# A change to a kernel

A Trainium2 kernel in Tile. Each change is traced through the code before it is run; then its result is given, and at the end why.

## The inputs

From the reference program:

~~~python
D_MODEL = 1024
BATCH = 1
SEQ = 1024
DEPTH = 2
HEAD_DIM = 64
A_Q_HEADS = 8
A_KV_HEADS = 2
A_GROUP = A_Q_HEADS // A_KV_HEADS
WINDOW = 128
BLOCK = 128
B_HEADS = 8
A_WIDTH = A_Q_HEADS * HEAD_DIM
A_KV_WIDTH = A_KV_HEADS * HEAD_DIM
B_WIDTH = B_HEADS * HEAD_DIM
ATTN_WIDTH = A_WIDTH + B_WIDTH
ATTN_SPLITS = (A_WIDTH, A_KV_WIDTH, A_KV_WIDTH, B_WIDTH, B_WIDTH, B_WIDTH, B_HEADS, ATTN_WIDTH)
ATTN_IN = sum(ATTN_SPLITS)
REL_BUCKETS = 32
REL_MAX_EXACT = 16
REL_MAX_DIST = 128
LRU_WIDTH = D_MODEL
LRU_BLOCKS = 8
LRU_BLOCK_W = LRU_WIDTH // LRU_BLOCKS
CONV_WIDTH = 4
LRU_C = 8.0
N_ATTN_LAYERS = (DEPTH + 1) // 2
N_LRU_LAYERS = DEPTH // 2
EPS = 1e-6
kernel_name = "hybrid_swa_fox_rglru_adaln"
_drawn_inputs = setup_inputs
def setup_inputs(seed: int = 0) -> dict:
    key = jax.random.key(seed)
    ks = jax.random.split(key, 22)
    nrm = lambda k, shape, s: jax.random.normal(k, shape, jnp.float32) * s
    a0 = jax.random.uniform(ks[19], (N_LRU_LAYERS, LRU_WIDTH), jnp.float32, 0.9, 0.999) ** (1.0 / LRU_C)
    return {
        "x": nrm(ks[0], (BATCH, SEQ, D_MODEL), 1.0),
        "c": nrm(ks[1], (BATCH, D_MODEL), 1.0),
        "rel_bias": nrm(ks[2], (REL_BUCKETS, A_Q_HEADS), 0.2),
        "norm_g": 1.0 + nrm(ks[3], (DEPTH, D_MODEL), 0.05),
        "ada_w": nrm(ks[4], (DEPTH, D_MODEL, 3 * D_MODEL), 0.3 * D_MODEL ** -0.5),
        "ada_b": nrm(ks[5], (DEPTH, 3 * D_MODEL), 0.02),
        "attn_w_in": nrm(ks[6], (N_ATTN_LAYERS, D_MODEL, ATTN_IN), D_MODEL ** -0.5),
        "attn_sinks": nrm(ks[7], (N_ATTN_LAYERS, A_Q_HEADS), 0.5),
        "attn_b_f": jax.random.uniform(ks[8], (N_ATTN_LAYERS, B_HEADS), jnp.float32, 1.0, 4.0),
        "attn_w_out": nrm(ks[9], (N_ATTN_LAYERS, ATTN_WIDTH, D_MODEL), ATTN_WIDTH ** -0.5),
        "lru_w_in": nrm(ks[10], (N_LRU_LAYERS, D_MODEL, 2 * LRU_WIDTH), D_MODEL ** -0.5),
        "lru_conv_w": nrm(ks[11], (N_LRU_LAYERS, CONV_WIDTH, LRU_WIDTH), CONV_WIDTH ** -0.5),
        "lru_conv_b": nrm(ks[12], (N_LRU_LAYERS, LRU_WIDTH), 0.02),
        "lru_w_a": nrm(ks[13], (N_LRU_LAYERS, LRU_BLOCKS, LRU_BLOCK_W, LRU_BLOCK_W), LRU_BLOCK_W ** -0.5),
        "lru_b_a": nrm(ks[14], (N_LRU_LAYERS, LRU_WIDTH), 0.02),
        "lru_w_x": nrm(ks[15], (N_LRU_LAYERS, LRU_BLOCKS, LRU_BLOCK_W, LRU_BLOCK_W), LRU_BLOCK_W ** -0.5),
        "lru_b_x": nrm(ks[16], (N_LRU_LAYERS, LRU_WIDTH), 0.02),
        "lru_lambda": jnp.log(a0) - jnp.log1p(-a0),
        "lru_w_out": nrm(ks[17], (N_LRU_LAYERS, LRU_WIDTH, D_MODEL), LRU_WIDTH ** -0.5),
        "final_g": 1.0 + nrm(ks[18], (D_MODEL,), 0.05),
    }
def setup_inputs(seed=0):
    import zlib
    import numpy as np
    out = dict(_drawn_inputs(seed))
    spreads = {}
    factors = {'rel_bias': 8.0,
     'norm_g': 7.075,
     'ada_b': 2.854,
     'attn_sinks': 200.0,
     'attn_b_f': 3.761,
     'lru_conv_b': 4.899,
     'lru_b_a': 42.905,
     'lru_b_x': 36.412}
    for name, (base, spread) in spreads.items():
        noise = np.random.default_rng([zlib.crc32(name.encode()), seed]).standard_normal(out[name].shape)
        drawn = base * np.exp(spread * noise) if base else spread * noise
        out[name] = __import__('jax').numpy.asarray(drawn.astype(out[name].dtype))
    for name, factor in factors.items():
        out[name] = (out[name] * factor).astype(out[name].dtype)
    return out
~~~

## The kernel

This version passes the check below. Parts that the changes do not touch are left out, as marked.

~~~python
import collections
import math
from contextlib import ExitStack, contextmanager
import numpy as np
import concourse.bass as bass
import concourse.tile as tile
from concourse import mybir
from concourse.masks import make_identity
from concourse._compat import with_exitstack
F32 = mybir.dt.float32
F32R = mybir.dt.float32r
AF = mybir.ActivationFunctionType
ALU = mybir.AluOpType
PSUM = bass.MemoryType.PSUM
WARM = 6
EARLY = 12
NS = 5
# ... lines 18 to 24 stand in the diff
KT = D // P
HALF = 512
NB = S // P
BIG = 3.0e38
EPS = 1e-6
C_C, C_G0, C_G1, C_FG = 0, 8, 16, 24
C_AB0, C_AB1 = 32, 56
C_CW, C_CB, C_BA, C_BX, C_LAM = 80, 112, 120, 128, 136
NCOL = 144
T_AK, T_AQ, T_GATE, T_BQ, T_BK, T_BV = 0, 1, 5, 13, 17, 21
def r32(ap):
    return ap.bitcast(F32)
# ... lines 37 to 59 left out
):
# ... lines 61 to 74 left out
    def paced(name):
        ordered.add(name)
        yield
        ordered.discard(name)
    act, dve, gp = Queue("act", nc.scalar), Queue("dve", nc.vector), Queue("gp", nc.gpsimd)
    pe, sync = Queue("pe", nc.tensor), Queue("sync", nc.sync)
    ALL = {"act", "dve", "gp", "pe", "sync"}
    def copy(out, in_, scale=1.0):
        act.activation(out, in_, AF.Copy, scale=scale)
    def mul(eng, out, a, b):
        eng.tensor_tensor(out=out, in0=a, in1=b, op=ALU.mult)
    def add(eng, out, a, b):
        eng.tensor_tensor(out=out, in0=a, in1=b, op=ALU.add)
    def sub(eng, out, a, b):
        eng.tensor_tensor(out=out, in0=a, in1=b, op=ALU.subtract)
    const = ctx.enter_context(tc.tile_pool(name="const", bufs=1))
    wp = ctx.enter_context(tc.tile_pool(name="wp", bufs=1))
    hl = ctx.enter_context(tc.tile_pool(name="hl", bufs=1))
# ... lines 93 to 97 left out
    def ps_mm(name):
        return psA.tile([P, 512], F32, tag="mm", name=name)
    def ps_s(name):
        return psB.tile([P, 512], F32, tag="s", name=name)
    def ps_t(name):
        return psX[0].tile([P, 512], F32, tag="t", name=name)
    def hl_tile(slot, name, dt=F32R):
        return hl.tile([P, KT, HALF], dt, tag=f"hl{slot}", name=name)
    def ps_o(name):
        return psA.tile([P, 512], F32, tag="o", name=name)
    ident = const.tile([P, P], F32, name="ident")
    make_identity(nc, ident)
    ones = const.tile([P, P], F32, name="ones")
    gp.memset(ones, 1.0)
    tiny = const.tile([P, 1], F32, name="tiny")
    gp.memset(tiny, 1e-30)
# ... lines 114 to 118 left out
    def log1p_exp_neg_abs(out, z, pool, shape, tag):
        n = [0]
        def t():
            n[0] += 1
            return pool.tile(shape, F32, tag=f"{tag}{n[0]}", name=f"{tag}{n[0]}", bufs=1)
        u, w, c, r, l = t(), t(), t(), t(), t()
        dve.tensor_scalar(out=u, in0=z, scalar1=-1.0, scalar2=None, op0=ALU.mult)
        dve.tensor_tensor(out=u, in0=u, in1=z, op=ALU.min)
        act.activation(u, u, AF.Exp)
        dve.tensor_scalar(out=w, in0=u, scalar1=1.0, scalar2=None, op0=ALU.add)
        dve.scalar_tensor_tensor(out=c, in0=w, scalar=-1.0, in1=u, op0=ALU.add, op1=ALU.subtract)
        dve.reciprocal(r, w)
        act.activation(l, w, AF.Ln)
        mul(dve, c, c, r)
        sub(dve, out, l, c)
    cact = const.tile([P, KT], F32, name="cact")
    ce = const.tile([P, KT], F32, name="ce")
    act.activation(ce, col[:, C_C : C_C + 8], AF.Exp, scale=-1.0)
    dve.tensor_scalar(out=ce, in0=ce, scalar1=1.0, scalar2=None, op0=ALU.add)
    dve.reciprocal(ce, ce)
    mul(dve, cact, ce, col[:, C_C : C_C + 8])
# ... lines 140 to 144 left out
    at = l0a.enter_context(tc.tile_pool(name="at", bufs=2, reuse_waits="tile"))
    NP = 4
    BUFS = {"P": NP, "Q": 4, "KH": 3, "KL": 4, "yr": 1}
    def t4(tag, name, dt=F32, bufs=None):
        bufs = bufs or BUFS[tag]
        return at.tile([P, 1024], dt, tag=tag, name=name, bufs=bufs)
    xh = []
    for h in range(2):
        t = gyp.tile([P, KT, HALF], F32, tag="gy", name=f"x_{h}")
        xh.append(t)
    mm = pe.matmul
    def tp(out, in_):
        pe.transpose(out, in_, ident)
    mod = const.tile([P, 2, 24], F32, name="mod")
    gsc = const.tile([P, 2, KT], F32, name="gsc")
    crow = const.tile([P, S], F32, name="crow")
    def mod_dot(t, row, lay, j, initial):
        dve.tensor_tensor_reduce(
            out=t, in0=t, in1=row, op0=ALU.mult, op1=ALU.add, scale=1.0, scalar=initial,
            accum_out=mod[:, lay, j : j + 1],
        )
    def mod_first(c, part):
        j = 8 * part + c
        mod_dot(parts[c][part], crow_ps, 0, j, col[:, C_AB0 + j : C_AB0 + j + 1])
        if part:
            g = col[:, C_G0 + c : C_G0 + c + 1]
            act.activation(gsc[:, 0, c : c + 1], mod[:, 0, j : j + 1], AF.Identity, bias=g, scale=g)
    def scale_of(lay, k0, k1):
        g0 = C_G0 + 8 * lay
        dve.scalar_tensor_tensor(
            out=gsc[:, lay, k0:k1], in0=mod[:, lay, 8 + k0 : 8 + k1], scalar=1.0, in1=col[:, g0 + k0 : g0 + k1],
# ... lines 176 to 190 stand in the diff
        y = pool.tile([P, 8], F32, tag="ny", name=f"ny_{name}", bufs=2)[:, : 2 * nt]
        dve.tensor_scalar(out=v, in0=psq[:, 0 : 2 * nt], scalar1=1.0 / D, scalar2=EPS, op0=ALU.mult, op1=ALU.add)
        act.activation(y, v, AF.Sqrt)
        dve.reciprocal(y, y)
        dve.scalar_tensor_tensor(out=t, in0=v, scalar=-0.5, in1=y, op0=ALU.mult, op1=ALU.mult)
        mul(dve, t, t, y)
        dve.scalar_tensor_tensor(out=v, in0=t, scalar=1.5, in1=y, op0=ALU.add, op1=ALU.mult)
        vb = pool.tile([P, nt, P], F32, tag=tags[0], name=f"vb_{name}", bufs=2)
        dve.tensor_copy(vb, v.rearrange("p (i two) -> p i two", two=2)[:, :, 0:1].to_broadcast([P, nt, P]))
        def spread():
            prs = (ps or ps_t)(f"rs_{name}")
            for i in range(nt):
                tp(prs[:, i * P : (i + 1) * P], vb[:, i])
            if ps:
                return prs
            rs = pool.tile([P, w], F32, tag=tags[1], name=f"rsb_{name}", bufs=2)
            copy(rs, prs[:, :w])
            return rs, prs
        return spread
    def modulate_in(h, k, prs):
# ... lines 211 to 228 stand in the diff
        return split_raw(load_w(src, shape, name), shape, name)
    def split_raw(raw, shape, name):
        hi = wp.tile(shape, F32R, tag="whi", name=f"whi_{name}", bufs=4)
        lo = wp.tile(shape, F32R, tag="wlo", name=f"wlo_{name}", bufs=4)
        split(raw, hi, lo)
        return hi, lo
    def load_tile(src, name):
        parts = [split_w(src[:, 4 * i : 4 * i + 4], [P, 4, P], f"{name}_{i}") for i in range(2)]
        return [(parts[k // 4][0][:, k % 4], parts[k // 4][1][:, k % 4]) for k in range(KT)]
    def load_raw(src, name):
        return [(load_w(src[:, 4 * i : 4 * i + 4], [P, 4, P], f"{name}_{i}"), f"{name}_{i}") for i in range(2)]
# ... lines 240 to 250 stand in the diff
        for h in range(2):
            ps = ps_mm(f"ps_{name}_{h}")
            gemm(ps, w, hh[h], hlo[h])
            use(h, ps)
    gy = [None, None]
    def use_gate(i, h, ps):
        sg = at.tile([P, HALF], F32, tag="pth", name=f"sg_{i}_{h}")
        act.activation(sg, ps, AF.Sigmoid)
        mul(dve, gy[h][:, i], ps, sg)
    wtags = iter(["KH"] * 3 + ["Q"] * 4 + ["KL"] * 2 + ["yr"])
# ... lines 261 to 265 left out
    def load_start(k):
        raws[k] = wp.tile([P, 4, P], F32, tag="whi", name=f"raws4_{k}", bufs=4)
# ... lines 268 to 276 left out
    def load_x(h):
        for k0, k1 in ((0, 2), (2, 4), (4, 6), (6, 7), (7, 8)):
            sync.dma_start(xh[h][:, k0:k1], xT[:, h, k0:k1])
    hl_ada = {}
    parts = {}
    def load_block(c):
        if c < 4:
            if c % 2 == 0:
                hl_ada[c // 2] = hl.tile([P, 2, 2, S], F32, tag=f"hl{2 + c // 2}", name=f"ada0_{c}")
            parts[c] = [hl_ada[c // 2][:, c % 2, i] for i in range(2)]
        elif c == 6:
            t = at.tile([P, 2, S], F32, tag="V", name=f"ada0_{c}")
            parts[c] = [t[:, i] for i in range(2)]
        else:
            parts[c] = [t4("KL" if c == 7 else "P", f"ada0_{c}_{i}") for i in range(2)]
        for i in (1, 0):
            sync.dma_start(parts[c][i], ada0[:, c, i])
        load_start(c)
    def squares(h):
        x = xh[h]
        t = at.tile([P, 4, HALF], F32, tag="V", name=f"sq_{h}")
        sq = [t[:, i] for i in range(4)]
        sq += [at.tile([P, HALF], F32, tag=t, name=f"sq_{t}_{h}_{i}") for t in ("pth", "ptl") for i in range(2)]
        for k in (0, 2, 4, 6, 7):
            act.activation(sq[k], x[:, k], AF.Square)
        for k in (1, 3):
            mul(dve, sq[k], x[:, k], x[:, k])
        add(dve if h else gp, sq[0], sq[0], sq[1])
        add(dve, sq[2], sq[2], sq[3])
        mul(dve, sq[5], x[:, 5], x[:, 5])
        for k in (4, 6):
            add(dve, sq[k], sq[k], sq[k + 1])
        return sq[0:KT:2]
# ... lines 310 to 313 left out
    vb8 = at.tile([P, KT, P], F32, tag="P", name="vb8", bufs=NP)
    gp.tensor_copy(vb8, cact.unsqueeze(2).to_broadcast([P, KT, P]))
    pw = ps_o("warm")
    def warm(n):
        for _ in range(n):
            mm(pw[:, :P], ones, ones, start=True, stop=True)
# ... lines 320 to 324 left out
    sq = squares(0)
    psq = norm_sums(sq, HALF, "n0_0", ps_s)
    mod_first(0, 1)
    warm(WARM)
    spread = rstd_of(psq, HALF, at, ("ptl", "pth"), "n0_0", ps_s)
    mod_first(0, 0)
    split_start(0)
    prs = spread()
    warm(WARM)
    modulate_in(0, 0, prs)
    sps = [(ps_mm, ps_o, ps_s)[i // 2](f"pst_{i}") for i in range(NS)]
# ... lines 336 to 341 left out
    ws, graw = [[]], {}
    for c in range(KT):
        if c + 1 < KT:
# ... lines 345 to 347 left out
            modulate_in(0, c + 1, prs)
        if c + 4 < KT:
            load_block(c + 4)
        if c == 3:
            graw[NS] = []
            for n in range(2):
                t = wp.tile([P, 4, P], F32, tag="wlo", name=f"raw_gate_{n}", bufs=4)
                sync.dma_start(t, gate_w(NS)[:, 4 * n : 4 * n + 4])
                graw[NS].append((t, f"gate_{NS}_{n}"))
            load_x(1)
            for i in range(NS + 1, KT):
                graw[i] = gate_raw(i)
        if c in (5, 6):
            ws[0] += half_of(graw[NS][c - 5])
        if c == 6:
            for i in range(2):
                copy(crow[:, i * HALF : (i + 1) * HALF], crow_ps[:, i * HALF : (i + 1) * HALF])
            sq = squares(1)
            add(dve, sq[2], sq[2], sq[3])
            add(dve, sq[0], sq[0], sq[1])
        for i in range(NS):
            for n, w in enumerate(start_w(i, c)):
                mm(sps[i], w, hh[0][:, c], start=(c == 0 and n == 0), stop=False)
        for i in range(NS):
            mm(sps[i], start_w(i, c)[0], hlo[0][:, c], start=False, stop=(c + 1 == KT))
    start.close()
    psX[0] = ctx.enter_context(tc.tile_pool(name="psT", bufs=2, space=PSUM))
    sync.dma_start(nsink, sinks.partition_broadcast(P))
    sync.dma_start(bfb, b_f.partition_broadcast(P))
    rbt = at.tile([32, 8], F32, tag="rbt", name="rbt", bufs=1)
    sync.dma_start(rbt, rel_bias)
    gy[0] = gyp.tile([P, KT, HALF], F32, tag="gy", name="gy_0")
    gy[1] = gyp.tile([P, KT, HALF], F32, tag="gy", name="gy_1")
    hh.append(hl_tile(2, "hh_1"))
# ... lines 382 to 426 stand in the diff
    units = collections.deque()
    for m in range(0, 32, 4):
        units += [(m, m + 1), (m + 2,), (m + 3,)] if m < 24 else [(m + i,) for i in range(4)]
    held = {1: 0, 2: 0}
    def fetch():
        while units and held[len(units[0])] < 3 - len(units[0]):
            u = units.popleft()
            n = len(u)
            held[n] += 1
            t = at.tile([P, 2, S], F32, tag="V", name=f"ada_{u[0]}") if n == 2 else t4("P", f"ada_{u[0]}").unsqueeze(1)
            sync.dma_start(t, ada[:, u[0] : u[0] + n])
            for i, m in enumerate(u):
                chunks[m] = t[:, i], n if i + 1 == n else 0
    def mod_steps(n):
        for _ in range(min(n, 32 - ndone[0])):
            m = ndone[0]
            lay, c0 = ((0, 16), (1, 0), (1, 8), (1, 16))[m // KT]
            j = c0 + m % KT
            t, n = chunks.pop(m)
            ab = C_AB0 + 24 * lay + j
            mod_dot(t, crow, lay, j, col[:, ab : ab + 1])
            ndone[0] += 1
            if n:
                held[n] -= 1
            fetch()
    NV = 264
    wvs, fraw = [], []
    def load_v(i):
        if i == 0:
            fraw.append(at.tile([P, KT, 8], F32, tag="sp5", name="wfr", bufs=1))
            sync.dma_start(fraw[0], wv[:, :, 128:136])
        return [load_w(wv[:, 4 * i : 4 * i + 4, c : c + P], [P, 4, P], f"wv_{i}_{c}") for c in (0, 136)]
    def split_v(i, raws):
        whi = at.tile([P, 4, NV], F32R, tag="KH", name=f"wvh_{i}", bufs=3)
        wlo = at.tile([P, 4, NV], F32R, tag="Q", name=f"wvl_{i}", bufs=4)
        split(fraw[0][:, 4 * i : 4 * i + 4], whi[:, :, 128:136], wlo[:, :, 128:136])
        for raw, c in zip(raws, (0, 136)):
            split(raw, whi[:, :, c : c + P], wlo[:, :, c : c + P])
        wvs.append((whi, wlo))
    fetch()
    oht = at.tile([32, 384], F32, tag="ptl", name="oht")
# ... lines 468 to 474 stand in the diff
    mod_steps(3)
    rd = dram.tile([8, RUN, 384], F32, name="rd")
    for i in range(KT):
# ... lines 478 to 486 stand in the diff
            mm(pr[0:8, 0:384], rbt, oht, start=True, stop=True)
            add(dve, mrow, pr[0:8, 0:384], mrow)
            sync.dma_start(rd, mrow.unsqueeze(1).to_broadcast([8, RUN, 384]))
        if i == 2:
            rws = load_v(0)
        elif i == 4:
            split_v(0, rws)
# ... lines 494 to 499 stand in the diff
        return at.tile([P, NB, 2, P], F32R, tag="V", name=name, bufs=2)
    va, vb0 = vtile("va"), vtile("vb0")
    z = at.tile([P, NB, 8], F32, tag="fz", name="fz", bufs=1)
    for tb in range(NB):
        h, o = tb // 4, (tb % 4) * P
        ps = (ps_mm, ps_o)[tb % 2](f"ps_v_{tb}")
        for k in range(KT):
            whi, wlo = wvs[k // 4]
            for i, (a, b) in enumerate(((hh[h], whi), (hh[h], wlo), (hlo[h], whi))):
# ... lines 509 to 512 left out
        for v, c0 in ((va, 0), (vb0, 136)):
            src = ps[:, c0 : c0 + P].rearrange("p (h d) -> p h d", h=2)
            copy(v[:, tb, :, 0:64], src)
            sub(dve, v[:, tb, :, 64:128], src, r32(v[:, tb, :, 0:64]))
        add(dve, z[:, tb], ps[:, 128:136], bfb)
        mod_steps(1)
    mod_steps(2)
    lf = at.tile([P, NB, 8], F32, tag="lf", name="lf", bufs=1)
    log1p_exp_neg_abs(lf, z, at, [P, NB, 8], "sp")
    dve.scalar_tensor_tensor(out=lf, in0=z, scalar=0.0, in1=lf, op0=ALU.min, op1=ALU.subtract)
    gd = dram.tile([8, NB, S], F32, name="gd")
    def decay():
        t = t4("yr", "loc")
        loc = [t[32 * (n % 4) : 32 * (n % 4) + 8] for n in range(NB)]
        for q in range(2):
            pt = ps_t(f"lfT_{q}")
            for i in range(4):
                pe.transpose(pt[0:8, i * P : (i + 1) * P], lf[:, 4 * q + i], ident)
            for i in range(4):
                b = 4 * q + i
                dve.tensor_tensor_scan(
                    out=loc[b][:, b * P : (b + 1) * P], data0=ones[0:8], data1=pt[0:8, i * P : (i + 1) * P],
                    initial=0.0, op0=ALU.mult, op1=ALU.add,
                )
        for n in range(NB):
            if n:
                dve.tensor_scalar(
                    out=loc[n][:, : n * P], in0=loc[n - 1][:, : n * P], scalar1=loc[n - 1][:, n * P - 1 : n * P],
                    scalar2=None, op0=ALU.subtract,
                )
            sync.dma_start(gd[:, n, : (n + 1) * P], loc[n][:, : (n + 1) * P])
    bias = []
    for i in range(2):
# ... lines 546 to 551 left out
        bias.append(t)
    def use_q(q, name):
        def use(h, ps):
            o = slice(h * HALF, (h + 1) * HALF)
            for hd, (a, b) in enumerate(((0, 64), (64, 0))):
                copy(q[hd][a : a + 64, o], ps[a : a + 64], scale=-0.125)
                dve.scalar_tensor_tensor(
                    out=q[hd][b : b + 64, o], in0=ps[a : a + 64], scalar=-0.125,
                    in1=r32(q[hd][a : a + 64, o]), op0=ALU.mult, op1=ALU.subtract,
                )
        return use
    def use_k(kh, kl):
        def use(h, ps):
            o = slice(h * HALF, (h + 1) * HALF)
            for hd, (a, b) in enumerate(((0, 64), (64, 0))):
                copy(kh[hd][a : a + 64, o], ps[a : a + 64])
                lo = kl[hd][a : a + 64, o]
                sub(dve, lo, ps[a : a + 64], r32(kh[hd][a : a + 64, o]))
                if hd:
                    dve.tensor_copy(kh[hd][b : b + 64, o], r32(kh[hd][a : a + 64, o]))
                else:
                    copy(kh[hd][b : b + 64, o], ps[a : a + 64])
                gp.tensor_copy(kl[hd][b : b + 64, o], r32(lo))
# ... lines 575 to 577 left out
    def scores(ps, q, n, kh, kl, ks):
        nq = slice(n * P, (n + 1) * P)
        mm(ps, q[:, nq], kh[:, ks], start=True, stop=False)
        mm(ps, q[:, nq], kl[:, ks], start=False, stop=True)
    def split_t(pt, w, name):
        hi = at.tile([P, HALF], F32R, tag="pth", name=f"pth_{name}")
        lo = at.tile([P, HALF], F32R, tag="ptl", name=f"ptl_{name}")
        copy(hi[:, :w], pt[:, :w])
        sub(dve, lo[:, :w], pt[:, :w], r32(hi[:, :w]))
        return hi, lo
    def gather(o, y, hd, j):
        a, b = ((0, 64), (64, 0))[hd]
        tmp = at.tile([P, 2, P], F32, tag="tmp", name="tmp")
        copy(tmp[a : a + 64], o[b : b + 64])
        add(dve, y[a : a + 64, 2 * j : 2 * j + 2], o[a : a + 64], tmp[a : a + 64])
    def inverse(rs, j, name):
        rs = rs[:, 2 * j : 2 * j + 2]
        dve.reciprocal(rs, rs)
        rb = at.tile([P, 2, 2, 64], F32, tag="rb", name=f"rb_{name}")
        gp.tensor_copy(rb, rs.unsqueeze(3).to_broadcast([P, 2, 2, 64]))
        return rb
    def finish(y, rb, ti, j, name):
        h, off = (2 * j) // 4, (2 * j % 4) * P
        g = gy[h][:, ti, off : off + 256]
        pt = ps_t(f"rbT_{name}")
        for r in range(2):
            tp(pt[:, r * P : (r + 1) * P], rb[:, r].rearrange("p a b -> p (a b)"))
        mul(dve, g, pt[:, 0:256], g)
        mul(gp, g, g, y[:, 2 * j : 2 * j + 2].rearrange("p a b -> p (a b)"))
    def heads_out(name):
        y = t4("yr", f"y_{name}", bufs=1).rearrange("p (n q) -> p n q", n=NB)
        rs = at.tile([P, NB, 2], F32, tag="rs", name=f"rs_{name}")
        return y, rs
    def unit_a(p, j, q, kh, kl, out):
        kv = p // 2
        box = {}
        def score(r):
            y, rs = out()
            if r == 0:
                box["pr"] = t4("P", f"pA_{p}_{j}").rearrange("p (r h k) -> p r h k", r=2, h=2)
                box["sk"] = at.tile([P, 2, 2], F32, tag="sk", name=f"skA_{p}_{j}")
# ... lines 619 to 623 left out
            k0 = max(n - 1, 0) * P
# ... lines 625 to 654 left out
        def product(r):
            n = 2 * j + r
            f0 = 0 if n else 1
            if r == 0:
                box["o"] = ps_o(f"oA_{p}_{j}")
            o = box["o"]
            for i, src in enumerate(box[r]):
                for f in range(f0, 2):
                    mm(
# ... lines 664 to 671 left out
        def end():
            finish(out()[0], box["rb"], p, j, f"A_{p}_{j}")
        two = range(2)
        return {
# ... lines 676 to 678 left out
            "E": [(0.22, end)],
# ... lines 680 to 687 left out
    def unit_b(p, hd, j, src, out):
        hx = 2 * p + hd
        prs, box = [], {}
        def score(r, i):
            q, kh, kl, v = src()
            y, rs = out()
# ... lines 694 to 696 left out
            if i == 0:
                pr_ = t4("P", f"p{nm}")
                prs.append(pr_)
                sync.dma_start(pr_[:, :e], gd[hx, n, :e].partition_broadcast(P))
                gp.affine_select(
# ... lines 702 to 704 left out
                box["mn"] = at.tile([P, 2], F32, tag="mn", name=f"mn{nm}")
            pr_, mn = prs[r], box["mn"]
            a, b, bu = pieces(n)[i]
            ps = ps_s(f"s{nm}_{i}")
            scores(ps[:, : b - a], q[hd], n, kh[hd], kl[hd], slice(a, b))
            dve.tensor_tensor_reduce(
                out=pr_[:, a:bu], in0=ps[:, : bu - a], in1=pr_[:, a:bu], op0=ALU.add, op1=ALU.min,
                scale=1.0, scalar=BIG if i == 0 else mn[:, 0:1], accum_out=mn[:, i : i + 1],
            )
            if i == len(pieces(n)) - 1:
                act.activation(
                    pr_[:, :e], pr_[:, :e], AF.Exp, bias=mn[:, i : i + 1], scale=-1.0,
                    accum_out=rs[:, n, hd : hd + 1],
                )
                if hd and r:
                    box["rb"] = inverse(rs, j, f"B_{p}_{j}")
        def turn(mg):
            nm = f"B_{hx}_{j}_{mg}"
            pt = ps_t(f"pt{nm}")
            where, w = [], 0
            for m in (2 * mg, 2 * mg + 1):
                r0 = 1 if m == 2 * j + 1 else 0
                where.append((m, r0, w))
                for r in range(r0, 2):
                    tp(pt[:, w : w + P], prs[r][:, m * P : (m + 1) * P])
                    w += P
            box[mg] = (where, *split_t(pt, w, nm))
        def product(mg):
            v = src()[3]
            if mg == 0:
                box["o"] = ps_o(f"oB_{hx}_{j}")
            o = box["o"]
            where, hi, lo = box.pop(mg)
            for i, t in enumerate((hi, lo)):
                for m, r0, w0 in where:
                    mm(
# ... lines 741 to 745 left out
        def end():
            finish(out()[0], box["rb"], 4 + p, j, f"B_{p}_{j}")
        return {
            "S": [
                (2 * max(b - a, 128) / 2400, lambda r=r, i=i: score(r, i))
                for r in range(2) for i, (a, b, _) in enumerate(pieces(2 * j + r))
# ... lines 752 to 754 left out
            "E": [(0.22, end)] if hd else [],
            "P": 2,
        }
    def use_v(v, name):
        def use(h, ps):
            t = at.tile([P, HALF], F32, tag="tv", name=f"vt_{name}_{h}", bufs=1)
            copy(t, ps)
            def later():
                pt = ps_t(f"vT_{name}_{h}")
                for i in range(4):
                    tp(pt[:, i * P : (i + 1) * P], t[:, i * P : (i + 1) * P])
                for hd in range(2):
                    src = pt.rearrange("p (t h d) -> p t h d", t=4, h=2)[:, :, hd]
                    o = v[:, 4 * h : 4 * h + 4, hd]
                    copy(o[:, :, 0:64], src)
                    sub(dve, o[:, :, 64:128], src, r32(o[:, :, 0:64]))
# ... lines 771 to 777 stand in the diff
        for n, (_, ks, xs, use) in enumerate(jobs):
            if n + 1 < len(jobs):
                ws[n + 1] = jobs[n + 1][0]()
            else:
                ahead()
            w = ws.pop(n)
            for h, (xhi, xlo) in xs().items():
                ps = ps_mm(f"ps_fill_{h}")
                cnt = 0
                for k in ks:
                    whi, wlo = w[k]
                    for i, (a, b) in enumerate(((whi, xhi), (wlo, xhi), (whi, xlo))):
                        mm(ps, a, b[:, k], start=(k == ks[0] and i == 0), stop=(k == ks[-1] and i == 2))
# ... lines 791 to 796 stand in the diff
                    late.append(x)
    def both():
        return {h: (hh[h], hlo[h]) for h in range(2)}
    def lazy(make):
        got = []
        def get():
            if not got:
                got.append(make())
            return got[0]
        return get
    def job(ti, name, use):
        return (lazy(lambda: load_tile(wt[ti], name)), range(KT), both, use)
    kha = [t4("KH", f"kha_{i}", F32R) for i in range(2)]
    kla = [t4("KL", f"kla_{i}", F32R) for i in range(2)]
    def q_job(ti, name):
        q = lazy(lambda: qtiles(name))
        return q, job(ti, name, lambda h, ps: use_q(q(), name)(h, ps))
# ... lines 814 to 837 left out
    slots, first_slot = [], {}
# ... lines 839 to 841 left out
    due = collections.defaultdict(list)
    k = 0
    while ti_ < len(units) or any(x >= k for x in due):
        slot = list(due.pop(k, []))
        if ti_ < len(units) and ti_ in sdone and k > sdone[ti_] + GAP_T:
            u = units[ti_]
            if t_left is None:
# ... lines 849 to 858 left out
        if si < len(units):
            held = sum(u["P"] for n, u in enumerate(units[: si + 1]) if n not in tdone or tdone[n] + GAP_P >= k)
# ... lines 861 to 867 left out
        slots.append(slot)
        k += 1
    def weave(slots, gen, total, first=0):
        cost = [sum(c for c, _ in s) for s in slots]
        left = total - sum(next(gen) for _ in range(first))
        for i, slot in enumerate(slots):
            rest = sorted(cost[i:])
            level, acc = 0.0, 0.0
            for n, c in enumerate(rest):
# ... lines 877 to 883 left out
            for _, f in slot:
                f()
                budget[0] += part
                while budget[0] > 0 and gen is not None:
                    c = next(gen, None)
                    if c is None:
# ... lines 890 to 892 left out
        if gen is not None:
# ... lines 894 to 896 left out
    ordered.add("pe")
    def total(js):
        return sum(len(ks) * 3 * len(list(xs())) * MM for _, ks, xs, _ in js)
    for n, _ in enumerate(fill(jobs[0], jobs[1][0][0])):
        if n == 48:
            decay()
        elif n == 60:
# ... lines 904 to 912 left out
    def split_act(ti, h):
        if h == len(yh):
            yh.append(hl_tile(3 * h, f"yh_{h}"))
            if h:
                tags = ("Q", "Q", "KH", "KL")
                yl.append(Parts([t4(t, f"yl_1_{i}", F32R) for i, t in enumerate(tags)]))
            else:
                yl.append(hl_tile(1, "yl_0"))
        copy(yh[h][:, ti], gy[h][:, ti])
        sub(dve if ti % 2 else gp, yl[h][:, ti], gy[h][:, ti], r32(yh[h][:, ti]))
    def then_split(job):
        weights, ks, xs, use = job
# ... lines 925 to 932 stand in the diff
            out=xn, in0=ps, scalar=mod[:, lay, 16 + e : 17 + e], in1=xn, op0=ALU.mult, op1=ALU.add
        )
    x1, w7, wo = [], [], []
    def use_o0(e):
        def use(h, ps):
            residual(x1[0][:, e], ps, 0, e)
            with paced("act"):
                if e:
                    split_act(e - 1, 1)
            if e == 4:
                w7.append(at.tile([P, 2, KT, P], F32R, tag="V", name="w7"))
                for i in range(2):
                    es = slice(4 * i, 4 * i + 4)
                    raw = at.tile([P, 4, P], F32, tag="tv", name=f"w7raw_{i}", bufs=1)
                    sync.dma_start(raw, wo0.rearrange("e p k c -> p e k c")[:, es, KT - 1])
                    split(raw, w7[0][:, 0, es], w7[0][:, 1, es])
# ... lines 949 to 957 left out
    for i in range(7):
        weave(slots[cuts[i] : cuts[i + 1]], fill(jobs[i + 1], jobs[i + 2][0][0]), total(jobs[i + 1]), 0 if i else FIRST)
    def square_sum(sqa, xn, e, pool, name, tag="sq"):
        if e == 0:
            act.activation(sqa, xn, AF.Square)
        else:
            sq = pool.tile([P, xn.shape[-1]], F32, tag=tag, name=f"sq_{name}_{e}", bufs=2)
            act.activation(sq, xn, AF.Square)
            add(dve, sqa, sqa, sq)
    x1.append(hl_tile(2, "x1_0", F32))
    for e in range(KT):
        sync.dma_start(x1[0][:, e], xT[:, 0, e])
    split_act(KT - 2, 0)
# ... lines 971 to 973 left out
    weave(slots[cuts[7] :], fill(o0, lambda: load_o0c(0)), total(o0))
    split_act(KT - 1, 0)
    x1d = dram.tile([P, 2, KT, HALF], F32, name="x1d")
    x1.append(Parts([t4("P", f"x1_1_{i}") for i in range(4)]))
    h1h, h1l = [], []
    sqt = [t4("KH", f"sqs_{i}").rearrange("p (h s) -> p h s", h=2) for i in range(2)]
    sqa, sq7 = ([t[:, h] for h in range(2)] for t in sqt)
    def end_o0(h, e, ps):
        x = x1[h][:, e]
        residual(x, ps, 0, e)
        sync.dma_start(x1d[:, h, e], x)
        if h == 0 or e + 1 < KT:
            square_sum(sqa[h], x, e, at, f"o0_{h}", "pth")
        else:
            act.activation(sq7[h], x, AF.Square)
    class Chain:
# ... lines 990 to 1009 stand in the diff
        turn[0] += 1
        return (ps_mm, ps_o)[turn[0] % 2](name)
    def products_of(ps, w, xhi, xlo, parts):
        for k in range(KT):
            gemm(ps, w, xhi, xlo, [k], first=(k == 0), last=(k == KT - 1))
            if k in parts:
                parts[k]()
    def o0b(e):
        ps = (ps_s, ps_t)[e % 2](f"ps_o0b_{e}")
        gemm(ps, {KT - 1: (w7[0][:, 0, e], w7[0][:, 1, e])}, yh[0], yl[0], range(KT - 1, KT))
        end_o0(0, e, ps)
    def both_o0b():
        o0b(KT - 2)
        split_act(KT - 1, 1)
        o0b(KT - 1)
    for e in range(KT):
        sync.dma_start(x1[1][:, e], xT[:, 1, e])
        load_o0c(e + 1)
        parts = {}
        if e == 0:
# ... lines 1030 to 1036 stand in the diff
    w01 = [load_tile(wl[0], "lx_0")]
    ps01 = []
    def proj1(ti, name, h, w, ps=None, parts={}):
        ps = ps or ps_1(f"ps_{name}_{h}")
# ... lines 1041 to 1047 stand in the diff
    l0.close()
    l1 = ctx.enter_context(ExitStack())
    y1p = ctx.enter_context(tc.tile_pool(name="y1p", bufs=1, reuse_waits="tile"))
    rp = l1.enter_context(tc.tile_pool(name="rp", bufs=1, reuse_waits="tile"))
    sp = const.tile([P, KT], F32, name="sp")
    lam = col[:, C_LAM : C_LAM + 8]
    log1p_exp_neg_abs(sp, lam, rp, [P, KT], "lm")
    nl = rp.tile([P, KT], F32, tag="nl", name="nl")
    dve.tensor_scalar(out=nl, in0=lam, scalar1=-1.0, scalar2=0.0, op0=ALU.mult, op1=ALU.max)
    add(dve, sp, sp, nl)
    nsp = const.tile([P, KT], F32, name="nsp")
    dve.tensor_scalar(out=nsp, in0=sp, scalar1=-8.0, scalar2=None, op0=ALU.mult)
    dve.tensor_scalar(out=sp, in0=sp, scalar1=8.0, scalar2=None, op0=ALU.mult)
# ... lines 1061 to 1065 left out
    jobs_l = collections.deque(jobs_l)
    ready = collections.deque()
    def next_weights():
        if jobs_l:
            ready.append(load_tile(wl[jobs_l[0][0]], jobs_l[0][1]))
            jobs_l.popleft()
    def proj_l(name, use):
        next_weights()
        w = ready.popleft()
        for h in range(2):
            use(h, proj1(0, name, h, w))
# ... lines 1077 to 1079 left out
    def use_x(c):
        xr = xrs[c] = rt("xr", c, w=S + 3, bufs=2)
        xc = xcs[c] = rt("xc", c, bufs=2)
        gp.memset(xr[:, 0:3], 0.0)
        def use(h, ps):
            o = h * HALF
            copy(xr[:, 3 + o : 3 + o + HALF], ps)
            act.activation(
                xc[:, o : o + HALF], ps, AF.Identity, bias=col[:, C_CB + c : C_CB + c + 1],
                scale=col[:, C_CW + 24 + c : C_CW + 25 + c],
# ... lines 1090 to 1092 left out
    def load_r(c):
        wrs[c] = {}
        for src, t in ((wa, "r"), (wx, "i")):
            raw = rt("wr", c, w=P, bufs=2)
            sync.dma_start(raw, src[:, c])
            wrs[c][t] = rt("wrh", c, F32R, w=P, bufs=2), rt("wrl", c, F32R, w=P, bufs=2)
            copy(wrs[c][t][0], raw)
            sub(dve, wrs[c][t][1], raw, r32(wrs[c][t][0]))
    def recurrence(c):
        xr, xc = xrs[c], xcs[c]
        for j in range(3):
            dve.scalar_tensor_tensor(
                out=xc, in0=xr[:, j : j + S], scalar=col[:, C_CW + 8 * j + c : C_CW + 8 * j + c + 1], in1=xc,
                op0=ALU.mult, op1=ALU.add,
# ... lines 1107 to 1109 left out
        sub(dve, xcl, xc, r32(xch))
        ri = []
        for src, cb, t in ((wa, C_BA, "r"), (wx, C_BX, "i")):
            whi, wlo = wrs[c][t]
            o = rt(t, c)
            for h in range(2):
                hs = slice(h * HALF, (h + 1) * HALF)
                ps = (ps_s if t == "r" else ps_t)(f"ps{t}_{c}_{h}")
                for i, (a, b) in enumerate(((whi, xch), (wlo, xch), (whi, xcl))):
                    pe.matmul(ps, a, b[:, hs], start=(i == 0), stop=(i == 2))
                act.activation(o[:, hs], ps, AF.Sigmoid, bias=col[:, cb + c : cb + c + 1])
# ... lines 1121 to 1123 left out
        act.activation(th, r, AF.Tanh, scale=sp[:, c : c + 1])
        act.activation(a_, r, AF.Exp, scale=nsp[:, c : c + 1])
        mul(dve, a2, a_, a_)
        dve.scalar_tensor_tensor(out=th, in0=a2, scalar=1.0, in1=th, op0=ALU.add, op1=ALU.mult)
        act.activation(th, th, AF.Sqrt, bias=tiny)
        mul(gp, i_, i_, xc)
        mul(dve, i_, i_, th)
        hs_ = hss[c] = rt("hs", c, bufs=2)
        dve.tensor_tensor_scan(out=hs_, data0=a_, data1=i_, initial=0.0, op0=ALU.mult, op1=ALU.add)
    def use_g(c):
        def use(h, ps):
            hs = slice(h * HALF, (h + 1) * HALF)
            sg = rp.tile([P, HALF], F32, tag="sg", name=f"sg_r{c}_{h}", bufs=2)
            act.activation(sg, ps, AF.Sigmoid)
            mul(dve, sg, ps, sg)
            mul(gp, sg, sg, hss[c][:, hs])
            copy(y1h[:, c, hs], sg)
            sub(gp, y1l[:, c, hs], sg, r32(y1h[:, c, hs]))
        return use
    for c in range(2):
        use = use_x(c)
        use(0, ps01[c])
        use(1, proj1(c, f"lx_{c}", 1, w01[c]))
# ... lines 1147 to 1156 left out
    xp = ctx.enter_context(tc.tile_pool(name="xp1", bufs=2, reuse_waits="tile"))
    wout = []
    for t0, tw in ((0, 512), (512, 256), (768, 256)):
        h, o = t0 // HALF, t0 % HALF
        ts = slice(t0, t0 + tw)
        xn = xp.tile([P, KT, tw], F32, tag="xn", name=f"x2_{t0}")
        sqa = xp.tile([P, tw], F32, tag="sqa", name=f"sqa2_{t0}")
        late_ = []
        for e in range(KT):
            if t0 == 0:
                if e % 4 == 1:
                    wr = [hl.tile([P, 4, KT, P], F32R, tag=f"hl{e // 4 * 2 + i}", name=f"wo1_{e}_{i}") for i in range(2)]
# ... lines 1169 to 1172 left out
                else:
                    for c in range(2):
                        raw = load_w(wo1[e][:, 4 * c : 4 * c + 4], [P, 4, P], f"wo1_{e}_{c}")
# ... lines 1176 to 1179 left out
            last = KT - 1 if t0 == 0 and e < AHEAD else KT
# ... lines 1181 to 1193 left out
            sqs.append(xp.tile([P, tw], F32, tag="sq", name=f"sq7_{t0}", bufs=2))
# ... lines 1195 to 1197 left out
        spread = rstd_of(norm_sums(sqs, tw, f"n2_{t0}"), tw, xp, ("vb", "rsb"), f"n2_{t0}")
        rs, prs = spread()
# ... lines 1200 to 1265 left out
~~~

## The check

Each version is built for the chip and then run in the instruction-level simulator with its race detector on. The run must end, and the outputs must be finite and agree with the reference within bounds. A version can fail by a data race, a semaphore race, a deadlock, NaN or inf, wrong values, a read of memory that it has not written, or a refusal by the build. The simulator fills memory that was never written with NaN and refuses most reads of bytes that still belong to an earlier tile. Tile gives a tile its slot at its first write; tiles of one tag take their slots in the order in which the code first writes them, while other ready work may be reordered; a deadlock over slots is found when the kernel is built.

## Change 1, to the kernel above

~~~diff
--- before.py
+++ after.py
@@ -18,7 +18,7 @@
 FIRST = 18
 AHEAD = 3
 RUN = 32
-AT_S, AT_E = 3, 7
+AT_S = 5
 P = 128
 S = 1024
 D = 1024
@@ -176,15 +176,19 @@
             op0=ALU.add, op1=ALU.mult,
         )
     def norm_sums(sq, w, name, ps=None):
+        psq, steps = sum_steps(sq, w, name, ps)
+        for f in steps:
+            f()
+        return psq
+    def sum_steps(sq, w, name, ps=None):
         psq = (ps or ps_t)(f"psq_{name}")
         sq = sq if isinstance(sq, list) else [sq]
-        for n, t in enumerate(sq):
-            for i in range(w // P):
-                mm(
-                    psq[:, 2 * i : 2 * i + 2], t[:, i * P : (i + 1) * P], ones[:, 0:2],
-                    start=(n == 0 and i == 0), stop=(n + 1 == len(sq) and i + 1 == w // P),
-                )
-        return psq
+        def step(n, i):
+            mm(
+                psq[:, 2 * i : 2 * i + 2], sq[n][:, i * P : (i + 1) * P], ones[:, 0:2],
+                start=(n == 0 and i == 0), stop=(n + 1 == len(sq) and i + 1 == w // P),
+            )
+        return psq, [lambda n=n, i=i: step(n, i) for n in range(len(sq)) for i in range(w // P)]
     def rstd_of(psq, w, pool, tags, name, ps=None):
         nt = w // P
         v, t = (psq[:, i * P : i * P + 2 * nt] for i in (1, 2))
@@ -211,18 +215,13 @@
         x, b = xh[h][:, k], mod[:, 0, k : k + 1]
         dve.scalar_tensor_tensor(out=x, in0=prs, scalar=gsc[:, 0, k : k + 1], in1=x, op0=ALU.mult, op1=ALU.mult)
         act.activation(hh[h][:, k], x, AF.Identity, bias=b)
-        if h == 0 and k == 0:
-            dve.scalar_tensor_tensor(
-                out=hlo[h][:, k], in0=x, scalar=b, in1=r32(hh[h][:, k]), op0=ALU.add, op1=ALU.subtract
-            )
-        else:
-            act.activation(x, x, AF.Identity, bias=b)
-            sub(gp, hlo[h][:, k], x, r32(hh[h][:, k]))
+        act.activation(x, x, AF.Identity, bias=b)
+        sub(gp, hlo[h][:, k], x, r32(hh[h][:, k]))
     def split(raw, hi, lo):
         copy(hi, raw)
         sub(gp, lo, raw, r32(hi))
     def load_w(src, shape, name):
-        raw = wp.tile(shape, F32, tag="raw", name=f"raw_{name}", bufs=2)
+        raw = wp.tile(shape, F32, tag="raw", name=f"raw_{name}", bufs=3)
         sync.dma_start(raw, src)
         return raw
     def split_w(src, shape, name):
@@ -240,11 +239,14 @@
     def half_of(raw):
         hi, lo = split_raw(raw[0], [P, 4, P], raw[1])
         return [(hi[:, k], lo[:, k]) for k in range(4)]
+    pending = collections.deque()
     def gemm(ps, w, xhi, xlo, ks=range(KT), first=True, last=True):
         for k in ks:
             whi, wlo = w[k]
             for i, (a, b) in enumerate(((whi, xhi), (wlo, xhi), (whi, xlo))):
                 mm(ps, a, b[:, k], start=(first and k == ks[0] and i == 0), stop=(last and k == ks[-1] and i == 2))
+                if pending:
+                    pending.popleft()()
     hh, hlo = [hl_tile(0, "hh_0")], [hl_tile(1, "hlo_0")]
     def proj(ti, name, use):
         w = load_tile(wt[ti], name)
@@ -382,45 +384,28 @@
     hlo.append(hl_tile(3, "hlo_1"))
     def gate_first(i):
         use_gate(i, 0, sps[i])
-    def first(k, x=None, hi=None, rs_=None, lay=0):
-        x, hi, r = (xh[1], hh[1], rs) if x is None else (x, hi, rs_)
-        b = [mod[:, lay, k + i : k + i + 1] for i in range(2)]
-        g = [gsc[:, lay, k + i : k + i + 1] for i in range(2)]
-        dve.scalar_tensor_tensor(out=x[:, k], in0=r, scalar=g[0], in1=x[:, k], op0=ALU.mult, op1=ALU.mult)
-        act.activation(hi[:, k], x[:, k], AF.Identity, bias=b[0])
-        mul(gp, x[:, k + 1], x[:, k + 1], r)
-        act.activation(x[:, k + 1], x[:, k + 1], AF.Identity, bias=b[1], scale=g[1])
-        copy(hi[:, k + 1], x[:, k + 1])
-    def second(k, x=None, hi=None, lo=None, lay=0):
-        x, hi, lo = (xh[1], hh[1], hlo[1]) if x is None else (x, hi, lo)
-        dve.scalar_tensor_tensor(
-            out=lo[:, k], in0=x[:, k], scalar=mod[:, lay, k : k + 1], in1=r32(hi[:, k]),
-            op0=ALU.add, op1=ALU.subtract,
-        )
-        sub(dve, lo[:, k + 1], x[:, k + 1], r32(hi[:, k + 1]))
     ws.append(half_of(graw[NS + 1][0]) + half_of(graw[NS + 1][1]))
     kl7 = [t4("KL", f"ws7_{i}", F32R).rearrange("p (k e) -> p k e", k=KT) for i in range(2)]
     for i, (raw, _) in enumerate(graw[NS + 2]):
         split(raw, *(t[:, 4 * i : 4 * i + 4] for t in kl7))
     ws.append([(kl7[0][:, k], kl7[1][:, k]) for k in range(KT)])
     sps.append(ps_s(f"pst_{NS}"))
-    gemm(sps[NS], ws[0], hh[0], hlo[0], range(6), last=False)
-    psq = norm_sums([sq[2], sq[0]], HALF, "n0_1")
+    gemm(sps[NS], ws[0], hh[0], hlo[0])
+    sps.append(ps_t(f"pst_{NS + 1}"))
+    gemm(sps[NS + 1], ws[1], hh[0], hlo[0], range(3), last=False)
+    psq, steps = sum_steps([sq[2], sq[0]], HALF, "n0_1")
+    pending.extend(steps)
+    gemm(sps[NS + 1], ws[1], hh[0], hlo[0], range(3, KT), first=False)
     spread = rstd_of(psq, HALF, at, ("ptl", "pth"), "n0_1", ps_t)
-    gemm(sps[NS], ws[0], hh[0], hlo[0], range(6, KT), first=False)
     for i in range(3):
         gate_first(i)
-    sps.append(ps_t(f"pst_{NS + 1}"))
-    gemm(sps[NS + 1], ws[1], hh[0], hlo[0], range(3), last=False)
+    sps.append(ps_mm(f"pst_{KT - 1}"))
+    gemm(sps[KT - 1], ws[2], hh[0], hlo[0], range(2), last=False)
     prs = spread()
-    gemm(sps[NS + 1], ws[1], hh[0], hlo[0], range(3, KT), first=False)
-    sps.append(ps_mm(f"pst_{KT - 1}"))
-    gemm(sps[KT - 1], ws[2], hh[0], hlo[0])
+    gemm(sps[KT - 1], ws[2], hh[0], hlo[0], range(2, KT), first=False)
     for k in range(KT):
         modulate_in(1, k, prs)
-        if k in (3, 5, 7):
-            gate_first((3 + k) // 2)
-    for i in (6, 7):
+    for i in range(3, KT):
         gate_first(i)
     dve.tensor_scalar(out=nsink, in0=nsink, scalar1=-1.0, scalar2=None, op0=ALU.mult)
     chunks, ndone = {}, [0]
@@ -468,7 +453,8 @@
     sync.dma_start(oht, onehot)
     mrow = at.tile([8, 384], F32, tag="ptl", name="mrow")
     sync.dma_start(mrow, maskrow)
-    sps = [ps_s("pst1_0"), ps_o("pst1_1")]
+    banks = (ps_mm, ps_o, ps_o, ps_s, ps_mm, ps_o, ps_s, ps_s)
+    sps = [banks[i](f"pst1_{i}") for i in range(2)]
     for k in range(KT):
         for i in range(2):
             gemm(sps[i], {k: start_w(i, k)}, hh[1], hlo[1], [k], first=(k == 0), last=(k == KT - 1))
@@ -478,9 +464,10 @@
         if i < 2:
             ps = sps[i]
         else:
-            ps = (ps_mm, ps_o)[i % 2](f"pst1_{i}")
+            ps = banks[i](f"pst1_{i}")
             gemm(ps, ws[i - NS] if i >= NS else {k: start_w(i, k) for k in range(KT)}, hh[1], hlo[1])
-            mod_steps(3 + (i == 7))
+            if i < 7:
+                mod_steps(3)
         use_gate(i, 1, ps)
         if i == 3:
             pr = ps_t("relrow")
@@ -494,6 +481,8 @@
             rws = load_v(1)
         elif i == 5:
             split_v(1, rws)
+        elif i == 7:
+            mod_steps(2)
     ordered.clear()
     ordered.add("pe")
     def vtile(name):
@@ -771,7 +760,7 @@
             return later
         return use
     MM = 512 / 2400
-    late = []
+    late, drip = [], collections.deque()
     def fill(jobs, ahead=lambda: None):
         jobs = list(jobs)
         ws = {0: jobs[0][0]()}
@@ -791,6 +780,8 @@
                         cnt += 1
                         if late and cnt == 9:
                             late.pop()()
+                        if drip and cnt % 4 == 0:
+                            drip.popleft()()
                         yield MM
                 x = use(h, ps)
                 if x:
@@ -925,8 +916,7 @@
         def use_and_split(h, ps):
             use(h, ps)
             if h == 0:
-                for ti in range(KT - 2):
-                    split_act(ti, 0)
+                drip.extend(lambda ti=ti: split_act(ti, 0) for ti in range(KT - 2))
         return weights, ks, xs, use_and_split
     def residual(xn, ps, lay, e):
         dve.scalar_tensor_tensor(
@@ -990,20 +980,35 @@
         def __init__(self, h, slots):
             self.h, self.slots = h, slots
         def sums(self):
-            self.spread = rstd_of(
-                norm_sums([sqa[self.h], sq7[self.h]][: 1 + self.h], HALF, f"n1_{self.h}"), HALF, at, ("ptl", "pth"), f"n1_{self.h}"
-            )
+            h = self.h
+            self.psq, steps = sum_steps([sqa[h], sq7[h]][: 1 + h], HALF, f"n1_{h}")
+            pending.extend(steps)
+            pending.append(self.root)
+        def root(self):
+            self.back = rstd_of(self.psq, HALF, at, ("ptl", "pth"), f"n1_{self.h}", ps_t)
+        def spread(self):
+            self.prs = self.back()
+            self.hi, self.lo = (hl_tile(self.slots[i], f"h1{'hl'[i]}_{self.h}") for i in range(2))
+            h1h.append(self.hi)
+            h1l.append(self.lo)
+        def pair(self, k0):
+            for k in (k0, k0 + 1):
+                x, hi, lo = (t[:, k] for t in (x1[self.h], self.hi, self.lo))
+                b = mod[:, 1, k : k + 1]
+                y = ps_s(f"xs_{self.h}_{k}") if k == k0 else x
+                dve.scalar_tensor_tensor(
+                    out=y, in0=self.prs, scalar=gsc[:, 1, k : k + 1], in1=x, op0=ALU.mult, op1=ALU.mult
+                )
+                act.activation(hi, y, AF.Identity, bias=b)
+                if k == k0:
+                    dve.scalar_tensor_tensor(out=lo, in0=y, scalar=b, in1=r32(hi), op0=ALU.add, op1=ALU.subtract)
+                else:
+                    act.activation(x, x, AF.Identity, bias=b)
+                    sub(gp, lo, x, r32(hi))
         def end(self):
-            r = self.spread()[0]
-            h, x = self.h, x1[self.h]
-            hi, lo = (hl_tile(self.slots[i], f"h1{'hl'[i]}_{h}") for i in range(2))
-            for k in range(0, KT + 2, 2):
-                if k < KT:
-                    first(k, x, hi, r, 1)
-                if k:
-                    second(k - 2, x, hi, lo, 1)
-            h1h.append(hi)
-            h1l.append(lo)
+            self.spread()
+            for k in range(0, KT, 2):
+                self.pair(k)
     chains = [Chain(0, (0, 1)), Chain(1, (2, 3))]
     turn = [0]
     def ps_1(name):
@@ -1030,7 +1035,11 @@
             parts = {k: lambda k=k: o0b(k) for k in range(KT - 2)}
             parts[KT - 2] = both_o0b
         elif e == 1:
-            parts = {AT_S: chains[0].sums, AT_E: chains[0].end}
+            parts = {AT_S: chains[0].sums}
+        elif e == 2:
+            parts = {0: chains[0].spread, 2: lambda: chains[0].pair(0), 6: lambda: chains[0].pair(2)}
+        elif e == 3:
+            parts = {2: lambda: chains[0].pair(4), 6: lambda: chains[0].pair(6)}
         ps = ps_1(f"ps_o0c_{e}")
         products_of(ps, wo[e], yh[1], yl[1], parts)
         end_o0(1, e, ps)
@@ -1041,7 +1050,7 @@
         products_of(ps, w, h1h[h], h1l[h], parts)
         return ps
     w01.append(load_tile(wl[1], "lx_1"))
-    ps01.append(proj1(0, "lx_0", 0, w01[0], parts={AT_S: chains[1].sums, AT_E: chains[1].end}))
+    ps01.append(proj1(0, "lx_0", 0, w01[0], parts={3: chains[1].sums, 6: chains[1].end}))
     ps01.append(proj1(1, "lx_1", 0, w01[1]))
     ordered.clear()
     l0a.close()
~~~

### Trace

1. The hunks in order:
   - `AT_S, AT_E` becomes `AT_S = 5`.
   - `norm_sums` is divided into `sum_steps` plus a loop; each step is one matmul into a `psq` bank.
   - `modulate_in` loses its special k=0 form. Tag `raw` goes from 2 to 3 buffers, 2 KiB more per partition.
   - `gemm` pops one `pending` entry per matmul.
   - The half-1 start reorders the `pst_5..7` gemms, `psq_n0_1`, `rs_n0_1` and the gates; `first` and `second` go.
   - The `pst1` tiles take their banks from `banks`.
   - The gate loop's `mod_steps(3 + (i == 7))` becomes `mod_steps(3)` for `i < 7`, and a `mod_steps(2)` joins at `i == 7`.
   - `fill` pops `drip`; `then_split` queues six splits there.
   - `Chain` becomes sums, root, spread and pair, with new `parts` at e = 1, 2, 3 and in `lx_0`.

2. Does `sum_steps` keep the accumulation? For w=512 the flags are unchanged: `start` only at n=0, i=0, `stop` at the last. The lambdas bind n and i. Other matmuls interleave, but into other tiles, hence other banks. The Trainium skill's PSUM page says `first_mm` clears the bank's bits in the quadrants written, so the later column pairs overwrite first and then add. That closes it.

3. Half-1 start: is every queued sum issued before `rstd_of`? `[sq[2], sq[0]]` gives 2·4 = 8 steps. `gemm(..., range(3, KT), first=False)` issues 5·3 = 15 matmuls and pops all 8. `rstd_of` follows. Closed by the count.

4. Tag `t` has two banks: `pst_6` is written first, `psq_n0_1` second, `rs_n0_1` third. Does `rs` need `pst_6`, whose reader `gate_first(6)` comes after `modulate_in(1, ...)`? Slots come from a free pool, and `psq` is released after the DVE copy into `vb`, which the transposes need anyway. The third tile can take that slot. `pst_7` uses `mm` after gates 0 and 1 have read their `mm` tiles, so no cycle shows there.

5. `banks`: pst1_0 to 7 take mm, o, o, s, mm, o, s, s. Indices 0 and 1 are held through the first k loop; each later tile is consumed by `use_gate(i, 1, ps)` before more of its tag are needed. Closes.

6. Chain 0: `sums` runs after k=5 of e=1. Pending holds 4 steps plus `root`, 5 entries. k=6 pops 3, k=7 pops 2, the last being `root`. `spread` at e=2, k=0 finds `back`. Pairs run at e=2 (k=2, 6) and e=3 (k=2, 6), so all eight columns are written before `lx_0`.

7. Chain 1: `sums` after k=3 leaves 8 steps plus `root` = 9. k=4, 5 and 6 pop 3 each, and `root` is the ninth, before `parts[6]` calls `end`. It fits exactly. `lx_0` at that point reads half 0 (`h1h[0]`), while `end` appends half 1.

8. Operands in `pair`: the first DVE operation has `prs` in PSUM and x in SBUF, and may write y to PSUM as F32. The low part reads y from PSUM and `hi` from SBUF. That is at most one PSUM tensor input, as the skill requires. The GpSimd `sub` runs only in the `else` branch, where lo, x and hi are all SBUF. `root` passes `ps_t`, so `back()` returns the bare tile rather than a tuple. In-place changes to `x1` follow the `x1d` store, which Tile orders.

9. `drip`: six splits are queued when half 0 is used. The half-1 pass pops at `cnt` 4, 8, ..., so six pops need 24 matmuls; eight ks give 24. All six are emitted by that pass if the job has the full `range(KT)`; the job line itself is not printed. `split_act(KT - 2, 0)` follows separately.

10. Now the modulation count. `mod_steps(n)` runs `min(n, 32 - ndone[0])` steps. All 32 are needed: m = 0–7 is layer 0 columns 16–23, 8–15 layer 1 columns 0–7, 16–23 layer 1 columns 8–15, and 24–31 layer 1 columns 16–23.
    Before: 3 ahead of the loop; i=2..6 give 15; i=7 gives 4; the `tb` loop gives 8; the last call gives 2. Sum: 32.
    After: 3, then 15 for i=2..6, then 2 at i=7, then 8, then 2. Sum: 30.

11. Is the shortfall made up? The changed `elif i == 7: mod_steps(2)` is reached once. Other printed calls are `mod_steps(3)` before the loop and again for i=2..6, `mod_steps(1)` eight times, and `mod_steps(2)`. The previous printed calls total exactly 32, so nothing printed supplies the missing two. Some later regions are unprinted, but no printed line drains the rest.

12. What remains unwritten? With `ndone` ending at 30, m=30 and m=31 never run `mod_dot`. For them j = 16 + 6 = 22 and 16 + 7 = 23. The only writer is `accum_out=mod[:, lay, j : j + 1]`, so `mod[:, 1, 22]` and `mod[:, 1, 23]` stay untouched. `mod_first` writes layer 0 only. `mod` is a single-buffer const tile with no memset printed.

13. Who reads them? `residual` uses `scalar=mod[:, lay, 16 + e : 17 + e]`; layer 1 with e=6 and 7 needs precisely columns 22 and 23. The layer-1 output loop runs `for e in range(KT)`; its residual line is unprinted, but `lay` is a parameter and the layer-1 gate has no other use. Layer-1 shift and scale, m=8–23, are complete, so the fault appears only at the end.

14. Do the two unused chunks hang anything first? `fetch` has already issued DMAs for them into `P` tiles; with no reader these release after the DMA. No printed wait depends on a read.

15. Forecast: the structural changes close, with chain 1's nine pops against nine matmuls the tightest. The modulation total falls to 30 of 32 on every schedule. The last two layer-1 gate columns keep the simulator's NaN fill; multiplied into the residual for e=6 and 7, it spreads through the final norm to the output. This should surface as NaN; a report of the unwritten read itself is the alternative.

Verdict before the run: it produces NaN or inf (chance of passing: 8 in 100).

### Result

The version read memory that it had not written, or went out of bounds.

~~~text
RuntimeError: Attempt to read data for sbuf tensor mod_105 (id: 17) accessed memory that's uninitialized
~~~

## Trying a fix

Steps 10 to 12 found this. The message's `mod_105` is likely the const tile `mod`, whose `mod[:, 1, 22]` and `mod[:, 1, 23]` no `mod_dot` fills. The repair must supply two steps; `i == 7` also restores 22 before `va` and `vb0` take tag `V`.

~~~diff
--- before.py
+++ after.py
@@ -483,5 +483,5 @@
             split_v(1, rws)
         elif i == 7:
-            mod_steps(2)
+            mod_steps(4)
     ordered.clear()
     ordered.add("pe")
~~~

The count becomes 3 + 15 + 4 + 8 + 2 = 32, so every column of `mod` is written. The pair (20, 21) is used up before `va` and `vb0` need both `V` slots, as in the passing version. The steps now follow `use_gate(7, 1, ps)`, a small reordering. The remaining risk is a fault in the new `Chain`, `drip` or bank order that the first failure hid; those were traced and closed. Chance of passing: 90 in 100.

The patched version passed the check.

The pass confirms that the restored count of 32 removes the unwritten read in the simulator's run; it was not run on a chip. The patch cures the fault and keeps the change's hunks; it gives up only the lower count at `i == 7`. A larger call before the loop would also fit the count. "those were traced and closed" is too strong: step 9 left the unprinted job line open. No hunk was tested alone.

## Why change 1 failed

The deciding rule comes from the code: the calls of `mod_steps` must add up to at least the 32 entries that `chunks` delivers (`min(n, 32 - ndone[0])` drops any excess), because nothing else printed computes the layer-1 gate columns. Before the change the call of 4 at `i == 7` met that sum exactly, with none to spare. A chip would be harmed too (not run): by the code, two gate columns would hold whatever those SBUF bytes held, and no later printed line writes them.

The trace in hindsight. Step 10 decided it: its 32 before and 30 after recount correctly, as do the columns in step 12. Step 15 is wrong in "This should surface as NaN": the simulator refused the read itself, which the step kept only as an alternative. Steps 11 to 13 rested partly on left-out lines (no further drain, no other writer of `mod`, the layer-1 residual call); the result confirms an unwritten read of `mod` without naming the column. Step 9 rested on an unprinted job length. The patched version keeps the drip, chain and bank changes, so its pass settles those doubts for the simulator only.

To carry over. When a change moves or resizes calls that drain a counted work list, add up all the calls before and after against the list's length, and map any missing items to the columns they alone write.
